# A change to a kernel

A Trainium2 kernel in raw Bass. Each change is traced through the code before it is run; then its result is given, and at the end why.

## The inputs

From the reference program:

~~~python
D_MODEL = 1024
BATCH = 1
SEQ = 256
DEPTH = 2
DEC_BATCH = 8
DEC_SEQ = 4
PAST_LEN = 2048
PAGE_SIZE = 128
N_A_LAYERS = (DEPTH + 1) // 2
N_B_LAYERS = DEPTH // 2
N_VRES = max(N_B_LAYERS - 1, 0)
CHUNK = 128
A_WIDTH = 2 * D_MODEL
A_GROUPS = 8
A_GROUP_DIM = A_WIDTH // A_GROUPS
HEAD_DIM = 64
N_HEADS = D_MODEL // HEAD_DIM
LORA_W = 64
LORA_A = 64
LORA_V = 32
LORA_G = 160
D_FF = 2816
N_EXPERTS = 8
TOP_K = 2
RMS_EPS = 1e-6
LN_EPS = 1e-5
GN_EPS = 64e-5
kernel_name = "gmlp_chunk_rwkv7_hybrid_step"
~~~

The reference program's inputs, by name, type and shape:

~~~text
x_prompt: float32 [1, 256, 1024]
x_sample: float32 [8, 4, 1024]
state_shift: float32 [1, 8, 1024]
state_wkv: float32 [1, 8, 16, 64, 64]
norm_mix_g: float32 [2, 1024]
norm_ffn_g: float32 [2, 1024]
norm_out_g: float32 [1024]
a_w_in: float32 [1, 1024, 4096]
a_b_in: float32 [1, 4096]
a_ln_g: float32 [1, 2048]
a_ln_b: float32 [1, 2048]
a_w_s: float32 [1, 8, 128, 128]
a_b_s: float32 [1, 8, 128]
a_w_out: float32 [1, 2048, 1024]
b_mu: float32 [1, 6, 1024]
b_w_rkv: float32 [1, 3, 1024, 1024]
b_w0: float32 [1, 1024]
b_w1: float32 [1, 1024, 64]
b_w2: float32 [1, 64, 1024]
b_a0: float32 [1, 1024]
b_a1: float32 [1, 1024, 64]
b_a2: float32 [1, 64, 1024]
b_v0: float32 [0, 1024]
b_v1: float32 [0, 1024, 32]
b_v2: float32 [0, 32, 1024]
b_g1: float32 [1, 1024, 160]
b_g2: float32 [1, 160, 1024]
b_k_k: float32 [1, 1024]
b_k_a: float32 [1, 1024]
b_r_k: float32 [1, 16, 64]
b_lnx_g: float32 [1, 1024]
b_lnx_b: float32 [1, 1024]
b_w_out: float32 [1, 1024, 1024]
f_w_gate: float32 [1, 1024, 2816]
f_w_up: float32 [1, 1024, 2816]
f_w_down: float32 [1, 2816, 1024]
m_router: float32 [1, 1024, 8]
m_w_gate: float32 [1, 8, 1024, 2816]
m_w_up: float32 [1, 8, 1024, 2816]
m_w_down: float32 [1, 8, 2816, 1024]
~~~

## The kernel

This version passes the check below. Parts that the changes do not touch are left out, as marked.

~~~python
from contextlib import ExitStack
import concourse.bass as bass
from concourse import mybir
ALU = mybir.AluOpType
ACT = mybir.ActivationFunctionType
AX_X = mybir.AxisListType.X
F32 = mybir.dt.float32
F32R = mybir.dt.float32r
I32 = mybir.dt.int32
U32 = mybir.dt.uint32
P = 128
D, DC = 1024, 8
NP_, NB, NS = 256, 8, 4
SMP = NB * NS
T = NP_ + SMP
TILES = ((0, 128), (128, 128), (256, 32))
AW, AC = 2048, 16
G = 8
FF, FC = 2816, 22
H, HD = 16, 64
LW, LG = 64, 160
E_, CAP = 8, 96
# ... lines 23 to 27 left out
RING = 4
MRING = 8
ARENA = 49328
FRING = 3
HRING = 3
EPIECES = 33
ALL = E_ * EPIECES
def trunk_kernel(nc, a, out):
    with ExitStack() as ctx:
        def sb(name, shape, dt=F32):
            return ctx.enter_context(nc.sbuf_tensor(name, shape, dt))
        def sem(name):
            return ctx.enter_context(nc.semaphore(name))
        banks = [ctx.enter_context(nc.psum_tensor(f"bank{i}", [P, 512], F32)) for i in range(8)]
        xT = sb("xT", [P, DC, T])
# ... lines 43 to 45 left out
        ident = sb("ident", [P, P])
        ones = sb("ones", [P, P])
        halves = sb("halves", [P, P])
        eps = sb("eps", [P, 3])
        rt = sb("rt", [P, T])
        rinv = sb("rinv", [P, T])
        with nc.sbuf_tensor("arena", [P, ARENA], F32) as arena:
# ... lines 53 to 60 left out
            sgF = sbf("sgF", [P, 4, T], F32)
            hfF = sbf("hfF", [P, 4, T], F32)
# ... lines 63 to 81 stand in the diff
        def tokens(off, chunks=DC):
            return view(off, chunks * T, "p (c t) -> p c t", c=chunks)
        def slot(i, pattern, parts=P, n=SLOT, off=0, **kw):
            return view(i * SLOT + off, n, pattern, parts=parts, **kw)
        B = [RING * SLOT + DC * T * k for k in range(10)]
# ... lines 87 to 96 left out
        def vcol(name, c):
            return vec[:, col[name] + c:col[name] + c + 1]
# ... lines 99 to 116 left out
        QR = view(B[4], 2 * DC * T, "p (c r t) -> p c r t", c=DC, r=2)
# ... lines 118 to 159 left out
        h3T = tokens(B[8])
        def eview(off, n, pattern=None, parts=P, **kw):
            return view(off, n, pattern, parts=parts, mem=emem, **kw)
        tri = eview(0, P)
        slots_i = eview(128, CAP)
        exp_i = eview(224, E_)
        rbase = 256
        def rt3(k, dt=F32):
            v_ = eview(rbase + 32 * k, 27, "p (i e) -> p i e", i=3)
            return v_ if dt is F32 else v_.bitcast(dt)
        logit, top, topi, topf = rt3(0), rt3(1), rt3(2, U32), rt3(3)
# ... lines 171 to 176 stand in the diff
            v_tr v_evac v_aggr v_std v_rstd v_norm mix_ready mix_add mix_done ao_ready ffg_ready ffu_ready
            sg_ready hf_ready fd_ready masks memz last_cols last_tr last_rows shift_out xx_ready mx_ready
            lo1_ready lo1_done lo2_ready lo2_done kvr_ready kvr_done kk_raw kk_sq kn_ready kn_root kk_chain
# ... lines 180 to 191 stand in the diff
        w_in = a["a_w_in"][0].rearrange("(k p) n -> p k n", p=P)
# ... lines 193 to 226 left out
        for q in range(4):
            piece([(lambda s: slot(s, "p (k n) -> p k n", k=DC), w[:, :, 256 * q:256 * q + 256])],
                  "wo_ready", 2 * q + 2)
        sums, arrival = [0] * RING, []
# ... lines 231 to 236 stand in the diff
        def f_used(n):
            return ("ffu_ready" if n % 2 else "ffg_ready", n - n % 2 + 2) if n < 22 else ("fd_ready", n - 21)
        def norm_pe(k, sq):
            for c in range(DC):
                nc.tensor.wait_ge(S["sq_ready"], DC * k + c + 1)
                mm = nc.tensor.matmul(banks[6][:, 0:T], ones[:, :], sq[:, c, :],
                                      start=(c == 0), stop=(c == DC - 1))
            mm.then_inc(S["norm_sum"], 1)
        def norm_act(k, sq):
# ... lines 246 to 249 left out
            nc.scalar.activation(rt[:, :], banks[6][:, 0:T], ACT.Sqrt, bias=eps[:, 0:1],
                                 scale=1.0 / D).then_inc(S["rms_ready"], 1)
# ... lines 252 to 290 left out
        def expert_load(sp, rd, g):
            e, i = g // EPIECES, g % EPIECES
            if i < 20:
                w = a["m_w_up" if i % 4 >= 2 else "m_w_gate"][0, e].rearrange("(k p) n -> p k n", p=P)
                src = w[:, 4 * (i % 2):4 * (i % 2) + 4, 512 * (i // 4):512 * (i // 4) + 512]
                dst = ering[:, g % MRING, :].rearrange("p (k n) -> p k n", k=4)
            elif i < 22:
                w = a["m_w_up" if i == 21 else "m_w_gate"][0, e].rearrange("(k p) n -> p k n", p=P)
                src = w[:, :, 2560:FF]
                dst = ering[:, g % MRING, :].rearrange("p (k n) -> p k n", k=DC)
            else:
                src = a["m_w_down"][0].rearrange("e (r p k) n -> (e r) p (k n)", k=2, p=P)[e * 11 + (i - 22)]
# ... lines 303 to 309 stand in the diff
        def q_wait(eng, what, p, nth=0):
            for name, order in (("q_pe", Q_PE), ("q_act", Q_ACT), ("q_dve", Q_DVE)):
# ... lines 312 to 315 left out
        HID_AT = (6, 10, 14, 18, 21, 23)
# ... lines 317 to 323 stand in the diff
            return slice(64 * h2, 64 * h2 + 64)
        def bc(ap, axis, shape):
            return ap.unsqueeze(axis).to_broadcast(shape)
        block = ctx.enter_context(nc.Block())
        @block.sync
        def _(sp):
            sp.dma_start(xtok[:, 0, :], a["x_prompt"][0, 0:128, :]).then_inc(S["x_in"], 16)
            sp.dma_start(xtok[:, 1, :], a["x_prompt"][0, 128:256, :]).then_inc(S["x_in"], 16)
            sp.dma_start(xtok[0:SMP, 2, :], a["x_sample"].rearrange("b t d -> (b t) d")).then_inc(S["x_in"], 16)
            def stream(lo, hi):
                for n in range(lo, hi):
                    if n >= RING:
                        _, name, value = pieces[n - RING]
# ... lines 337 to 347 left out
            for st in steps:
# ... lines 349 to 358 left out
                if st[0] == "q_out":
                    p = st[1]
                    q_wait(sp, "q_oc", p, 1)
# ... lines 362 to 364 left out
            sp.wait_ge(S["st_row"], 2)
            for h2 in range(2):
                sp.dma_start(out["wkv_prompt"][0, 0].rearrange("(c h) i j -> h i c j", h=2)[h2],
                             wkvo[64 * h2:64 * h2 + 64, :, 64 * h2:64 * h2 + 64]).then_inc(S["st_out"], 16)
# ... lines 369 to 392 stand in the diff
            count = [0]
            def step(ins):
                count[0] += 1
                ins.then_inc(S["pool_order"], 1)
                pool.wait_ge(S["pool_order"], count[0])
            step(g.memset(ident[:, :], 0.0))
            g.affine_select(out=ident[:, :], in_=ident[:, :], compare_op=ALU.not_equal, fill=1.0, base=0,
                            pattern=[[-1, P]], channel_multiplier=1).then_inc(S["const"], 1)
            g.memset(ones[:, :], 1.0).then_inc(S["const"], 1)
# ... lines 402 to 409 left out
            g.affine_select(out=wsT, in_=wsT, compare_op=ALU.is_ge, fill=0.0, base=0,
                            pattern=[[0, G], [1, P]], channel_multiplier=-1).then_inc(S["ws_masked"], 1)
# ... lines 412 to 475 left out
            step(g.affine_select(out=tri, in_=tri, compare_op=ALU.is_gt, fill=0.0, base=0,
                                 pattern=[[1, P]], channel_multiplier=-1))
            g.iota(slots_i, pattern=[[1, CAP]], base=0, channel_multiplier=0,
                   allow_small_or_imprecise_dtypes=True).then_inc(S["r_const"], 1)
            g.iota(exp_i, pattern=[[1, E_]], base=0, channel_multiplier=0,
# ... lines 481 to 486 stand in the diff
            for name, n in VEC_ROWS:
                src = a[name]
                flat = {"b_mu": lambda: src.rearrange("a i (c p) -> (a i c) p", p=P),
# ... lines 490 to 501 left out
            for b in range(NB):
                t0 = NP_ + NS * b
# ... lines 504 to 666 left out
            for c in range(DC):
                act.wait_ge(S["gn_yc"], c + 1)
                s_.activation(rkT[:, c, :], yT[:, c, :], ACT.Square).then_inc(S["gn_sq"], 1)
            act.wait_ge(S["st_out"], 32)
            for c in range(DC):
                act.wait_ge(S["gn_var"], c + 1)
                s_.activation(t1T[:, c, :], banks[4 + c % 2][:, 0:T], ACT.Sqrt, bias=eps[:, 2:3], scale=1.0 / HD) \
# ... lines 674 to 708 stand in the diff
                        e_result(rd, e - 1)
                    if i in SILU_AT:
                        q = SILU_AT.index(i)
                        act.wait_ge(S["e_piece"], rd * ALL + g)
                        if not main(rd) or 6 * e + q:
                            act.wait_ge(S["e_he"], rd * 6 * E_ + (6 * e + q))
                        w = 512 if q < 5 else 256
                        s_.activation(sgE[:, 0:w], banks[0][0:CAP, 0:w], ACT.Silu).then_inc(S["e_sg"], 1)
                    if i in HID_AT:
                        q = HID_AT.index(i)
                        nb = 4 if q < 5 else 2
# ... lines 720 to 751 stand in the diff
            dve.wait_ge(S["tr_ready"], 1)
            v.tensor_copy(vec[:, 0:VEC_N], banks[7][:, 0:VEC_N]).then_inc(S["vec_ready"], 1)
            for c in range(DC):
                dve.wait_ge(S["tr_ready"], c + 2)
                v.tensor_copy(xT[:, c, :], banks[c % 2][:, 0:T]).then_inc(S["xt_ready"], 1)
            for hf in range(2):
                dve.wait_ge(S["ws_tr"], hf + 1)
# ... lines 759 to 888 left out
            v.tensor_tensor(QR[:, :, 0, :], QR[:, :, 0, :], dT, ALU.mult).then_inc(S["scaled"], 1)
            dve.wait_ge(S["exp_ready"], 3)
            v.tensor_tensor(aT, aT, t1T, ALU.mult).then_inc(S["scaled"], 1)
# ... lines 892 to 899 left out
            v.tensor_tensor(kT, kT, t1T, ALU.mult).then_inc(S["scaled"], 1)
# ... lines 901 to 903 left out
            v.tensor_tensor(QR[:, :, 1, :], QR[:, :, 1, :], kkT, ALU.mult).then_inc(S["scaled"], 1)
# ... lines 905 to 961 left out
                    v.tensor_copy(XXq[:, :, 1, :], bc(ident[0:SMP, 0:SMP], 1, [SMP, 2, SMP])).then_inc(S["q_dve"], 1)
# ... lines 963 to 988 left out
            for c in range(DC):
# ... lines 990 to 997 left out
                dve.wait_ge(S["r_chain"], 3 * c + 3)
                dve.wait_ge(S["g_ready"], c + 1)
                v.tensor_tensor(yT[:, c, :], banks[6 + c % 2][:, 0:T], yT[:, c, :], ALU.mult).then_inc(S["yg_ready"], 1)
            for c in range(DC):
                dve.wait_ge(S["wo_ready"], c + 1)
                v.tensor_tensor(xT[:, c, :], banks[c % 4][:, 0:T], xT[:, c, :], ALU.add).then_inc(S["xt_ready"], 1)
            norm_dve(3, col["norm_ffn_g"] + 8, tokens(B[8]))
            chain = [3 * DC]
            def link(ins):
# ... lines 1007 to 1013 stand in the diff
                link(v.max(out=top[0:n, i, 0:8], in_=logit[0:n, i, 0:8]))
                v.tensor_tensor(wts[0:n, i, 0:1], top[0:n, i, 1:2], top[0:n, i, 0:1], ALU.subtract).then_inc(S["r_e"], 1)
                link(v.max_index(out=topi[0:n, i, 0:8], in_max=top[0:n, i, 0:8], in_values=logit[0:n, i, 0:8]))
                link(v.tensor_copy(topf[0:n, i, 0:2], topi[0:n, i, 0:2]))
# ... lines 1018 to 1078 stand in the diff
                        e_result(rd, e - 1)
                    if i in MULT_AT:
                        q = MULT_AT.index(i)
                        w = 512 if q < 5 else 256
                        dve.wait_ge(S["e_piece"], rd * ALL + g)
                        dve.wait_ge(S["e_sg"], rd * 6 * E_ + (6 * e + q + 1))
                        if not main(rd) or 6 * e + q >= 2:
                            dve.wait_ge(S["e_htr"], rd * 6 * E_ + (6 * e + q - 1))
                        v.tensor_tensor(hS[:, q % 2, 0:w], banks[1][0:CAP, 0:w], sgE[:, 0:w], ALU.mult) \
                            .then_inc(S["e_he"], 1)
                    if i in HID_AT:
                        q = HID_AT.index(i)
                        nb = 4 if q < 5 else 2
                        dve.wait_ge(S["e_hh"], rd * 6 * E_ + (6 * e + q + 1))
# ... lines 1093 to 1127 stand in the diff
            pe.wait_ge(S["const"], 7)
# ... lines 1129 to 1545 left out
            pe.wait_ge(S["h_ready"], 4 * DC)
            pe.wait_ge(S["router_in"], 16)
            for i, (t0, n) in enumerate(TILES):
# ... lines 1549 to 1551 left out
                mm.then_inc(S["r_logit"], 1)
            for n in range(6):
# ... lines 1554 to 1565 stand in the diff
                    nj = TILES[j][1]
                    lhs = tri[0:n, 0:n] if j == i else ones[0:nj, 0:n]
# ... lines 1568 to 1570 left out
            for j in range(3):
                nj = TILES[j][1]
# ... lines 1573 to 1620 stand in the diff
                    pe.wait_ge(S["e_hl"], rd * 6 * E_ + (6 * e + q - 1))
                for j in range(4 if q < 5 else 2):
                    o = 256 * (j // 2)
                    mm = t.transpose(banks[6 + q % 2][:, CAP * j:CAP * j + CAP], hS[:, q % 2, o + j % 2:o + 256:2],
# ... lines 1625 to 1642 stand in the diff
                        b, w = ((i % 4) // 2, 512) if i < 20 else (i - 20, 256)
                        w2 = [x[:, g % HRING, :].rearrange("p (k n) -> p k n", k=kn) for x in (wH, wL)]
                        for k in range(kn):
                            kk = kn * half + k
                            mm = product(banks[b][0:CAP, 0:w], [x[:, kk, o:o + CAP] for x in (xgH, xgL)],
                                         [x[:, k, :] for x in w2], kk == 0, kk == DC - 1)
                    else:
                        r = i - 22
                        pe.wait_ge(S["e_hl"], rd * 6 * E_ + (6 * e + r // 2 + 1))
                        w2 = [x[:, g % HRING, :].rearrange("p (k n) -> p k n", k=2) for x in (wH, wL)]
                        for k in range(2):
                            for hf in range(2):
                                mm = product(banks[4 + hf][0:CAP, :], [x[:, 2 * r + k, :] for x in (hH, hL)],
                                             [x[:, k, 512 * hf:512 * hf + 512] for x in w2],
                                             i == 22 and k == 0, i == 32 and k == 1)
# ... lines 1658 to 1691 stand in the diff
    import numpy as np
# ... lines 1693 to 1706 left out
~~~

## The check

Each version is built for the chip and then run in the instruction-level simulator with its race detector on. The run must end, and the outputs must be finite and agree with the reference within bounds. A version can fail by a data race, a semaphore race, a deadlock, NaN or inf, wrong values, a read of memory that it has not written, or a refusal by the build. The simulator fills memory that was never written with NaN and refuses most reads of bytes that still belong to an earlier tile.

## Change 1, to the kernel above

~~~diff
--- before.py
+++ after.py
@@ -63,19 +63,23 @@
         ering = sb("ering", [P, MRING, SLOT])
         wH = sb("wH", [P, HRING, SLOT], F32R)
         wL = sb("wL", [P, HRING, SLOT], F32R)
+        with nc.sbuf_tensor("hrow", [P, 3, D], F32) as hrow:
+            pass
+        hH, hL = [sb(name, [P, FC, CAP], F32R) for name in ("hH", "hL")]
+        with nc.sbuf_tensor("ytk", [P, 3, 2, D], F32) as ytk:
+            pass
+        xrow = sb("xrow", [P, 2, D])[0:CAP]
         xgH, xgL = [sb(name, [P, DC, 2 * CAP], F32R) for name in ("xgH", "xgL")]
-        hH, hL = [sb(name, [P, FC, CAP], F32R) for name in ("hH", "hL")]
-        htH = sb("htH", [P, 3, D], F32R)
-        yH = sb("yH", [P, D], F32R)[0:CAP]
+        ytk_rest = sb("ytk_rest", [P, D])
+        emem = sb("emem", [P, 1024])
+        xtk = sb("xtk", [P, 3, D])
+        yS = sb("yS", [P, D])
         sgE = sb("sgE", [P, 512])[0:CAP]
-        emem = sb("emem", [P, 1024])
-        htL = sb("htL", [P, 3, D], F32R)
-        yL = sb("yL", [P, D], F32R)[0:CAP]
-        Sx = sb("Sx", [P, 3, 2 * CAP], F32R)
-        GT = sb("GT", [P, T], F32R)[0:CAP]
+        outg = sb("outg", [P, D])
         hS = sb("hS", [P, 2, 512])[0:CAP]
-        gS = sb("gS", [P, 4])[0:CAP]
-        ytok = ering[:, 0:2, :].rearrange("p a n -> p (a n)")[:, 0:3 * D].rearrange("p (i n) -> p i n", i=3)
+        Sx = sb("Sx", [P, 3, 2 * CAP])
+        Dh = nc.dram_tensor("token_rows", (T, D), F32, kind="Internal").ap()
+        Dy = nc.dram_tensor("expert_rows", (E_ * CAP + 1, D), F32, kind="Internal").ap()
         def view(off, n, pattern=None, parts=P, mem=None, **kw):
             v = (arena if mem is None else mem)[0:parts, off:off + n]
             return v.rearrange(pattern, **kw) if pattern else v
@@ -171,6 +175,13 @@
         oh1, gate, chosen, place, wts = rt3(4), rt3(5), rt3(6), rt3(7), rt3(8)
         most = eview(rbase + 300, 2)
         most_i = eview(rbase + 302, 1).bitcast(I32)
+        tokid = eview(rbase + 304, 3)
+        pk = eview(rbase + 308, 6, "p (i k) -> p i k", i=3)
+        pk1, pk2, pk3 = [eview(rbase + 316 + 8 * k, 6, "p (i k) -> p i k", i=3) for k in range(3)]
+        ci = eview(rbase + 340, 6, "p (i k) -> p i k", i=3).bitcast(I32)
+        ixi = eview(rbase + 348, E_).bitcast(I32)
+        ost = eview(rbase + 356, 9, "p (k i) -> p k i", k=3)
+        psel = eview(rbase + 368, 48, "p (i k e) -> p i k e", i=3, k=2)
         S = {}
         for name in """const pool_order vec_in x_in ws_in wsS_in router_in vec_ready tr_ready xt_ready sq_ready
             norm_sum rms_ready rinv_ready h_ready f_hi f_lo f_xh f_xl ws_tr ws_copied ws_masked z_ready gelu_done
@@ -180,12 +191,11 @@
             rk_ready rb_ready bon_ready scan_ready pc_ready tk_tr tk_act tk_dve sc_ready ms_ready xt0_ready
             xt_tr x0_ready t1_ready t1_done x_ready x_done w1_ready w1_done u_ready u_done s_ready s_scaled
             s_done y_ready y_done st_tr st_row st_out nat_in q_vx q_ux q_out gn_mean gn_yc gn_sq gn_var
-            gn_root g_ready yg_ready wo_ready r_const r_logit r_chain r_exp r_e r_sel r_pos r_most r_gate
-            h_tr h_act h_dve e_sx e_xg e_xga e_xgd e_piece e_hi e_lo e_sg e_he e_htr e_hh e_hl e_gtr e_gv e_ya e_yd
-            e_sc e_xt o_iota chunkv_out y_out q_pe q_act q_dve exp_ready scaled rows_in""".split():
+            gn_root g_ready yg_ready wo_ready r_const zero_out outg_in r_logit r_chain r_exp r_e r_sel r_pos r_most xtk_dve
+            h_tr h_act h_dve e_sx e_ix e_it e_rows e_xtr e_xga e_xgd e_piece e_hi e_lo e_sg e_he e_htr e_hh e_hl e_ya e_yd
+            e_yout hrow_out c_chain c_idx c_in c_add o_next o_std chunkv_out y_out q_pe q_act q_dve exp_ready scaled rows_in""".split():
             S[name] = sem(name)
-        landed = [sem(f"landed{i}") for i in range(RING)]
-        eland = [sem(f"expert_landed{i}") for i in range(MRING)]
+        landed = [sem(f"landed{i}") for i in range(MRING)]
         pieces = []
         def piece(loads, sem_name, value):
             pieces.append((loads, sem_name, value))
@@ -231,6 +241,7 @@
         for n, (loads, _, _) in enumerate(pieces):
             sums[n % RING] += 16 * len(loads)
             arrival.append(sums[n % RING])
+        dense = sums + [0] * (MRING - RING)
         F_GU, FPIECES = 24, 38
         def f_words(n):
             return SLOT if n < 22 else 11 * P
@@ -303,7 +314,7 @@
                 dst = ering[:, g % MRING, :]
             if not main(rd) or g >= MRING:
                 sp.wait_ge(S["e_lo"], rd * ALL + (g - MRING + 1))
-            sp.dma_start(dst, src).then_inc(eland[g % MRING], 16)
+            sp.dma_start(dst, src).then_inc(landed[g % MRING], 16)
         Q_PE = ("q_score", "q_score", "q_s0t", "q_xtr", "q_qs", "q_t1", "q_xt2", "q_w1r", "q_u", "q_y", "q_st", "q_otr")
         Q_ACT = ("q_s0", "q_s0", "q_x", "q_w1t", "q_t1c", "q_w1", "q_uc", "q_yc", "q_oc", "q_oc")
         Q_DVE = ("q_ms", "q_ms", "q_xt0", "q_xt0", "q_xt2c", "q_stm", "q_stm", "q_send")
@@ -317,7 +328,6 @@
         TRANSPOSE_AT = (5, 9, 13, 17, 20, 22)
         GATE_AT = (0, 4, 8, 12, 16, 20)
         UP_AT = (2, 6, 10, 14, 18, 21)
-        XB = (2, 3, 6, 7)
         def main(rd):
             return isinstance(rd, int)
         def hrows(h2):
@@ -369,24 +379,34 @@
             stream(len(pieces) - 1, len(pieces))
             sp.wait_ge(S["wo_ready"], DC)
             sp.wait_ge(S["yg_ready"], DC)
-            for g in range(ALL):
-                expert_load(sp, 0, g)
+            def y_store(rd, e):
+                sp.wait_ge(S["e_ya"], rd * E_ + (e + 1))
+                sp.wait_ge(S["e_yd"], rd * E_ + (e + 1))
+                sp.dma_start(Dy[CAP * e:CAP * e + CAP, :], yS[0:CAP, :]).then_inc(S["e_yout"], 16)
+            def e_round(rd):
+                for g in range(ALL):
+                    if g > EPIECES and g % EPIECES == 12:
+                        y_store(rd, g // EPIECES - 1)
+                    expert_load(sp, rd, g)
+                y_store(rd, E_ - 1)
+            for i, (t0, n) in enumerate(TILES):
+                sp.wait_ge(S["h_act"], i + 1)
+                sp.wait_ge(S["h_dve"], i + 1)
+                sp.dma_start(Dh[t0:t0 + n, :], hrow[0:n, i, :]).then_inc(S["hrow_out"], 16)
+            e_round(0)
             sp.wait_ge(S["r_most"], 2)
             with sp.If(sp.value_load(most_i[0:1, 0:1], min_val=0, max_val=T) > CAP):
                 with sp.Fori(0, 2) as ps:
-                    for g in range(ALL):
-                        expert_load(sp, ps + 1, g)
-            for n in range(6):
-                sp.wait_ge(S["h_act" if n % 2 == 0 else "h_dve"], 6 + n // 2 + 1)
-                i, q = n // 2, n % 2
+                    e_round(ps + 1)
+            for i, (t0, n) in enumerate(TILES):
+                sp.wait_ge(S["h_dve"], 3 + i + 1)
                 dst = out["y_sample"].rearrange("b t d -> (b t) d") if i == 2 else out["y_prompt"][0, P * i:P * i + P, :]
-                sp.dma_start(dst[:, 512 * q:512 * q + 512], ytok[0:TILES[i][1], i, 512 * q:512 * q + 512]) \
-                    .then_inc(S["y_out"], 16)
+                sp.dma_start(dst, ytk[0:n, i, 0, :]).then_inc(S["y_out"], 16)
             sp.wait_ge(S["chunkv_out"], 16)
             sp.wait_ge(S["shift_out"], 32)
             sp.wait_ge(S["q_out"], 16 * 2 * DC)
             sp.wait_ge(S["st_out"], 32)
-            sp.wait_ge(S["y_out"], 16 * 6)
+            sp.wait_ge(S["y_out"], 16 * 3)
         @block.gpsimd
         def _(pool):
             g = nc.gpsimd
@@ -481,6 +501,39 @@
                    allow_small_or_imprecise_dtypes=True).then_inc(S["r_const"], 1)
             g.memset(chosen, 0.0).then_inc(S["r_const"], 1)
             g.memset(place, 0.0).then_inc(S["r_const"], 1)
+            for i in range(3):
+                g.iota(tokid[:, i:i + 1], pattern=[[0, 1]], base=P * i, channel_multiplier=1,
+                       allow_small_or_imprecise_dtypes=True).then_inc(S["r_const"], 1)
+            g.memset(pk, 0.0).then_inc(S["r_const"], 1)
+            g.memset(topf, 0.0).then_inc(S["r_const"], 1)
+            step(g.memset(yS[0:1, :], 0.0))
+            pool.dma_start(Dy[E_ * CAP:E_ * CAP + 1, :], yS[0:1, :]).then_inc(S["zero_out"], 16)
+            pool.dma_start(outg[:, :], a["norm_out_g"].rearrange("(o n) -> o n", o=1).to_broadcast([P, D])) \
+                .then_inc(S["outg_in"], 16)
+            pool.wait_ge(S["zero_out"], 16)
+            pool.wait_ge(S["hrow_out"], 48)
+            def e_round(rd):
+                for e in range(E_):
+                    pool.wait_ge(S["e_it"], rd * E_ + (e + 1))
+                    if not main(rd) or e >= 2:
+                        pool.wait_ge(S["e_xtr"], rd * 2 * E_ + 2 * (e - 1))
+                    g.indirect_dma_start(out=xrow[:, e % 2, :], out_offset=None, in_=Dh[:, :],
+                                         in_offset=bass.IndirectOffsetOnAxis(ap=ixi[0:CAP, e:e + 1], axis=0)) \
+                        .then_inc(S["e_rows"], 16)
+                pool.wait_ge(S["c_idx"], rd + 1)
+                pool.wait_ge(S["e_yout"], rd * 16 * E_ + 16 * E_)
+                pool.wait_ge(S["e_piece"], rd * ALL + ALL)
+                for i, (_, n) in enumerate(TILES):
+                    for k in range(2):
+                        g.indirect_dma_start(out=ytk[0:n, i, k, :], out_offset=None, in_=Dy[:, :],
+                                             in_offset=bass.IndirectOffsetOnAxis(ap=ci[0:n, i, k:k + 1], axis=0)) \
+                            .then_inc(S["c_in"], 16)
+            e_round(0)
+            pool.wait_ge(S["r_most"], 2)
+            with pool.If(pool.value_load(most_i[0:1, 0:1], min_val=0, max_val=T) > CAP):
+                with pool.Fori(0, 2) as ps:
+                    pool.wait_ge(S["c_add"], ps * 6 + 6)
+                    e_round(ps + 1)
         @block.scalar
         def _(act):
             at = 0
@@ -674,35 +727,41 @@
                     .then_inc(S["gn_root"], 1)
             act.wait_ge(S["q_out"], 16 * 2 * DC)
             norm_act(3, tokens(B[9]))
-            for n in range(6):
+            for n in range(0, 6, 2):
                 act.wait_ge(S["h_tr"], n + 1)
                 i, q = n // 2, n % 2
                 rows = TILES[i][1]
-                s_.activation(htH[0:rows, i, 512 * q:512 * q + 512], banks[2 + n % 4][0:rows, :], ACT.Copy) \
+                s_.activation(hrow[0:rows, i, 512 * q:512 * q + 512], banks[2 + n % 4][0:rows, :], ACT.Copy) \
                     .then_inc(S["h_act"], 1)
             act.wait_ge(S["r_e"], 3)
             for i, (_, n) in enumerate(TILES):
                 s_.activation(wts[0:n, i, 1:2], wts[0:n, i, 0:1], ACT.Exp).then_inc(S["r_exp"], 1)
             def e_w_high(rd, g):
-                act.wait_ge(eland[g % MRING], rd * (16 * ALL // MRING) + 16 * (g // MRING + 1))
+                act.wait_ge(landed[g % MRING], dense[g % MRING] + rd * (16 * ALL // MRING) + 16 * (g // MRING + 1))
                 if not (main(rd) and g < HRING):
                     act.wait_ge(S["e_piece"], rd * ALL + (g - HRING + 1))
                 s_.activation(wH[:, g % HRING, :], ering[:, g % MRING, :], ACT.Copy).then_inc(S["e_hi"], 1)
-            def e_x_high(rd, pair):
-                for j in range(4):
-                    act.wait_ge(S["e_xg"], rd * 16 + (4 * pair + j + 1))
-                    s_.activation(xgH[:, 2 * j:2 * j + 2, :], banks[XB[j]][:, 0:4 * CAP].rearrange("p (c s) -> p c s", c=2),
+            def e_x_high(rd, e):
+                for j in range(2):
+                    act.wait_ge(S["e_xtr"], rd * 2 * E_ + (2 * e + j + 1))
+                    s_.activation(xgH[:, 4 * j:4 * j + 4, CAP * (e % 2):CAP * (e % 2) + CAP],
+                                  banks[2 + j][:, 0:4 * CAP].rearrange("p (c s) -> p c s", c=4),
                                   ACT.Copy).then_inc(S["e_xga"], 1)
             def e_result(rd, e):
                 act.wait_ge(S["e_piece"], rd * ALL + (e + 1) * EPIECES)
-                act.wait_ge(S["e_gv"], rd * E_ + (e + 1))
-                for hf in range(2):
-                    s_.activation(yH[:, 512 * hf:512 * hf + 512], banks[4 + hf][0:CAP, :], ACT.Copy,
-                                  scale=gS[:, 0:1]).then_inc(S["e_ya"], 1)
+                if not main(rd) or e:
+                    act.wait_ge(S["e_yout"], rd * 16 * E_ + 16 * e)
+                s_.activation(yS[0:CAP, 0:512], banks[4][0:CAP, :], ACT.Copy).then_inc(S["e_ya"], 1)
+            for n in range(0, 6, 2):
+                act.wait_ge(S["h_tr"], 6 + n + 1)
+                i, q = n // 2, n % 2
+                rows = TILES[i][1]
+                s_.activation(xtk[0:rows, i, 512 * q:512 * q + 512], banks[4 + n % 4][0:rows, :], ACT.Copy) \
+                    .then_inc(S["h_act"], 1)
             def e_round(rd):
                 e_w_high(rd, 0)
+                e_w_high(rd, 1)
                 e_x_high(rd, 0)
-                e_w_high(rd, 1)
                 for g in range(ALL):
                     e, i = g // EPIECES, g % EPIECES
                     if i == 0 and e:
@@ -720,32 +779,24 @@
                         act.wait_ge(S["e_htr"], rd * 6 * E_ + (6 * e + q + 1))
                         s_.activation(hH[:, 4 * q:4 * q + nb, :], banks[6 + q % 2][:, 0:nb * CAP]
                                       .rearrange("p (j s) -> p j s", j=nb), ACT.Copy).then_inc(S["e_hh"], 1)
-                    if i == 15:
-                        act.wait_ge(S["e_gtr"], rd * E_ + (e + 1))
-                        s_.activation(GT, banks[2][0:CAP, 0:T], ACT.Copy)
-                        s_.activation(gS[:, 0:1], banks[3][0:CAP, 0:1], ACT.Copy).then_inc(S["e_gv"], 1)
-                    if i == 27 and e % 2 and e < E_ - 1:
-                        e_x_high(rd, e // 2 + 1)
+                    if i == 27 and e < E_ - 1:
+                        e_x_high(rd, e + 1)
                     if g + 2 < ALL:
                         e_w_high(rd, g + 2)
                 e_result(rd, E_ - 1)
             e_round(0)
             with act.If(act.value_load(most_i[0:1, 0:1], min_val=0, max_val=T) > CAP):
                 with act.Fori(0, 2) as ps:
+                    act.wait_ge(S["c_add"], ps * 6 + 6)
                     e_round(ps + 1)
-                act.wait_ge(S["e_xt"], DC * 3 * E_)
-            sq = tokens(B[9])
-            for c in range(DC):
-                act.wait_ge(S["e_xt"], DC * (E_ - 1) + c + 1)
-                s_.activation(sq[:, c, :], xT[:, c, :], ACT.Square).then_inc(S["sq_ready"], 1)
-            act.wait_ge(S["norm_sum"], 5)
-            s_.activation(rt[:, :], banks[0][:, 0:T], ACT.Sqrt, bias=eps[:, 0:1], scale=1.0 / D).then_inc(S["rms_ready"], 1)
-            for n in range(0, 6, 2):
-                act.wait_ge(S["h_tr"], 6 + n + 1)
-                i, q = n // 2, n % 2
-                rows = TILES[i][1]
-                s_.activation(ytok[0:rows, i, 512 * q:512 * q + 512], banks[2 + n % 4][0:rows, :], ACT.Copy) \
-                    .then_inc(S["h_act"], 1)
+                act.wait_ge(S["c_add"], 18)
+            for i, (_, n) in enumerate(TILES):
+                act.wait_ge(S["c_add"], 2 * i + 2)
+                s_.activation(ytk[0:n, i, 1, :], xtk[0:n, i, :], ACT.Square, accum_out=ost[0:n, 0, i:i + 1]) \
+                    .then_inc(S["o_std"], 1)
+                act.wait_ge(S["o_std"], 2 * i + 1)
+                s_.activation(ost[0:n, 1, i:i + 1], ost[0:n, 0, i:i + 1], ACT.Sqrt, bias=eps[0:n, 0:1], scale=1.0 / D) \
+                    .then_inc(S["o_std"], 1)
         @block.vector
         def _(dve):
             v = nc.vector
@@ -1007,7 +1058,7 @@
                 chain[0] += 1
                 ins.then_inc(S["r_chain"], 1)
                 dve.wait_ge(S["r_chain"], chain[0])
-            dve.wait_ge(S["r_const"], 4)
+            dve.wait_ge(S["r_const"], 9)
             for i, (_, n) in enumerate(TILES):
                 dve.wait_ge(S["r_logit"], 3)
                 link(v.tensor_copy(logit[0:n, i, 0:8], banks[i // 2][0:n, 8 * i:8 * i + 8]))
@@ -1018,61 +1069,87 @@
                 link(v.tensor_scalar(oh1[0:n, i, 0:8], exp_i[0:n, :], topf[0:n, i, 0:1], None, ALU.is_equal))
                 v.scalar_tensor_tensor(out=chosen[0:n, i, 0:8], in0=exp_i[0:n, :], scalar=topf[0:n, i, 1:2],
                                        in1=oh1[0:n, i, 0:8], op0=ALU.is_equal, op1=ALU.add).then_inc(S["r_sel"], 1)
-            for n in range(6):
-                dve.wait_ge(S["h_act"], n + 1)
+            for n in range(1, 6, 2):
+                dve.wait_ge(S["h_tr"], n + 1)
                 i, q = n // 2, n % 2
                 rows = TILES[i][1]
-                v.tensor_tensor(htL[0:rows, i, 512 * q:512 * q + 512], banks[2 + n % 4][0:rows, :],
-                                htH[0:rows, i, 512 * q:512 * q + 512].bitcast(F32), ALU.subtract).then_inc(S["h_dve"], 1)
+                v.tensor_copy(hrow[0:rows, i, 512 * q:512 * q + 512], banks[2 + n % 4][0:rows, :]).then_inc(S["h_dve"], 1)
             dve.wait_ge(S["r_pos"], 1)
             for i, (_, n) in enumerate(TILES):
                 link(v.tensor_copy(place[0:n, i, 0:8], banks[1][0:n, 32 + 8 * i:40 + 8 * i]))
+            def e_slots(rd, e):
+                if not main(rd) or e >= 2:
+                    dve.wait_ge(S["e_ix"], rd * E_ + (e - 1))
+                o = CAP * (e % 2)
+                for i, (_, n) in enumerate(TILES):
+                    v.tensor_scalar(Sx[0:n, i, o:o + CAP], slots_i[0:n, :], place[0:n, i, e:e + 1],
+                                    chosen[0:n, i, e:e + 1], ALU.is_equal, ALU.mult).then_inc(S["e_sx"], 1)
+            def e_index(rd, e):
+                dve.wait_ge(S["e_ix"], rd * E_ + (e + 1))
+                v.tensor_copy(ixi[0:CAP, e:e + 1], banks[3][0:CAP, 500:501]).then_inc(S["e_it"], 1)
+            e_slots(0, 0)
             v.reduce_max(most[:, 0:1], banks[1][:, 64:72], AX_X).then_inc(S["r_most"], 1)
+            e_index(0, 0)
             dve.wait_ge(S["r_most"], 1)
             v.tensor_copy(most_i, most[:, 0:1]).then_inc(S["r_most"], 1)
-            def e_slots(rd, pair):
-                if not main(rd) or pair:
-                    dve.wait_ge(S["e_gtr"], rd * E_ + 2 * pair)
-                for i, (_, n) in enumerate(TILES):
-                    for j in range(2):
-                        e = 2 * pair + j
-                        v.tensor_scalar(Sx[0:n, i, CAP * j:CAP * j + CAP], slots_i[0:n, :], place[0:n, i, e:e + 1],
-                                        chosen[0:n, i, e:e + 1], ALU.is_equal, ALU.mult).then_inc(S["e_sx"], 1)
             def e_w_low(rd, g):
                 dve.wait_ge(S["e_hi"], rd * ALL + (g + 1))
                 v.tensor_tensor(wL[:, g % HRING, :], ering[:, g % MRING, :], wH[:, g % HRING, :].bitcast(F32),
                                 ALU.subtract).then_inc(S["e_lo"], 1)
-            def e_x_low(rd, pair):
-                for j in range(4):
-                    dve.wait_ge(S["e_xga"], rd * 16 + (4 * pair + j + 1))
-                    v.tensor_tensor(xgL[:, 2 * j:2 * j + 2, :],
-                                    banks[XB[j]][:, 0:4 * CAP].rearrange("p (c s) -> p c s", c=2),
-                                    xgH[:, 2 * j:2 * j + 2, :].bitcast(F32), ALU.subtract).then_inc(S["e_xgd"], 1)
+            def e_x_low(rd, e):
+                for j in range(2):
+                    dve.wait_ge(S["e_xga"], rd * 2 * E_ + (2 * e + j + 1))
+                    o = CAP * (e % 2)
+                    v.tensor_tensor(xgL[:, 4 * j:4 * j + 4, o:o + CAP],
+                                    banks[2 + j][:, 0:4 * CAP].rearrange("p (c s) -> p c s", c=4),
+                                    xgH[:, 4 * j:4 * j + 4, o:o + CAP].bitcast(F32), ALU.subtract).then_inc(S["e_xgd"], 1)
             def e_result(rd, e):
-                dve.wait_ge(S["e_gv"], rd * E_ + (e + 1))
-                for hf in range(2):
-                    dve.wait_ge(S["e_ya"], rd * 2 * E_ + (2 * e + hf + 1))
-                    v.scalar_tensor_tensor(out=yL[:, 512 * hf:512 * hf + 512], in0=banks[4 + hf][0:CAP, :],
-                                           scalar=gS[:, 0:1], in1=yH[:, 512 * hf:512 * hf + 512].bitcast(F32),
-                                           op0=ALU.mult, op1=ALU.subtract).then_inc(S["e_yd"], 1)
-            def e_add(rd, e, c):
-                dve.wait_ge(S["e_sc"], rd * DC * E_ + (e * DC + c + 1))
-                v.tensor_tensor(xT[:, c, :], banks[2 + c % 2][:, 0:T], xT[:, c, :], ALU.add).then_inc(S["e_xt"], 1)
+                dve.wait_ge(S["e_piece"], rd * ALL + (e + 1) * EPIECES)
+                if not main(rd) or e:
+                    dve.wait_ge(S["e_yout"], rd * 16 * E_ + 16 * e)
+                v.tensor_copy(yS[0:CAP, 512:1024], banks[5][0:CAP, :]).then_inc(S["e_yd"], 1)
+            def c_index(rd):
+                v.tensor_scalar(pk1, pk, 0.0, None, ALU.is_ge).then_inc(S["c_chain"], 1)
+                dve.wait_ge(S["c_chain"], rd * 4 + 1)
+                v.scalar_tensor_tensor(out=pk2, in0=pk, scalar=float(CAP), in1=pk1, op0=ALU.is_lt, op1=ALU.mult) \
+                    .then_inc(S["c_chain"], 1)
+                v.scalar_tensor_tensor(out=pk3, in0=topf[:, :, 0:2], scalar=float(CAP), in1=pk, op0=ALU.mult,
+                                       op1=ALU.add).then_inc(S["c_chain"], 1)
+                dve.wait_ge(S["c_chain"], rd * 4 + 3)
+                v.scalar_tensor_tensor(out=pk1, in0=pk3, scalar=float(-E_ * CAP), in1=pk2, op0=ALU.add, op1=ALU.mult) \
+                    .then_inc(S["c_chain"], 1)
+                dve.wait_ge(S["c_chain"], rd * 4 + 4)
+                v.tensor_scalar(ci, pk1, float(E_ * CAP), None, ALU.add).then_inc(S["c_idx"], 1)
+            def combine(rd):
+                for i, (_, n) in enumerate(TILES):
+                    for k in range(2):
+                        dve.wait_ge(S["c_in"], rd * 96 + 96)
+                        if k:
+                            dve.wait_ge(S["c_add"], rd * 6 + (2 * i + 1))
+                        v.scalar_tensor_tensor(out=xtk[0:n, i, :], in0=ytk[0:n, i, k, :], scalar=wts[0:n, i, 3 + k:4 + k],
+                                               in1=xtk[0:n, i, :], op0=ALU.mult, op1=ALU.add).then_inc(S["c_add"], 1)
             for i, (_, n) in enumerate(TILES):
                 dve.wait_ge(S["r_exp"], 3)
                 link(v.tensor_scalar(wts[0:n, i, 2:3], wts[0:n, i, 1:2], 1.0, None, ALU.add))
                 link(v.reciprocal(wts[0:n, i, 3:4], wts[0:n, i, 2:3]))
                 link(v.tensor_tensor(wts[0:n, i, 4:5], wts[0:n, i, 1:2], wts[0:n, i, 3:4], ALU.mult))
-                link(v.tensor_scalar(oh1[0:n, i, 0:8], oh1[0:n, i, 0:8], wts[0:n, i, 3:4], None, ALU.mult))
-                link(v.tensor_scalar(gate[0:n, i, 0:8], exp_i[0:n, :], topf[0:n, i, 1:2], wts[0:n, i, 4:5],
-                                     ALU.is_equal, ALU.mult))
-                v.tensor_tensor(gate[0:n, i, 0:8], gate[0:n, i, 0:8], oh1[0:n, i, 0:8], ALU.add).then_inc(S["r_gate"], 1)
-            dve.wait_ge(S["r_gate"], 3)
+                for k in range(2):
+                    link(v.scalar_tensor_tensor(out=psel[0:n, i, k, :], in0=exp_i[0:n, :], scalar=topf[0:n, i, k:k + 1],
+                                                in1=place[0:n, i, 0:8], op0=ALU.is_equal, op1=ALU.mult,
+                                                accum_out=pk[0:n, i, k:k + 1]))
+            for n in range(1, 6, 2):
+                dve.wait_ge(S["h_tr"], 6 + n + 1)
+                i, q = n // 2, n % 2
+                rows = TILES[i][1]
+                v.tensor_copy(xtk[0:rows, i, 512 * q:512 * q + 512], banks[4 + n % 4][0:rows, :]).then_inc(S["xtk_dve"], 1)
             def e_round(rd):
-                e_slots(rd, 0)
+                if not main(rd):
+                    e_slots(rd, 0)
+                    e_index(rd, 0)
                 e_w_low(rd, 0)
+                e_w_low(rd, 1)
                 e_x_low(rd, 0)
-                e_w_low(rd, 1)
+                c_index(rd)
                 for g in range(ALL):
                     e, i = g // EPIECES, g % EPIECES
                     if i == 0 and e:
@@ -1093,35 +1170,31 @@
                         v.tensor_tensor(hL[:, 4 * q:4 * q + nb, :], banks[6 + q % 2][:, 0:nb * CAP]
                                         .rearrange("p (j s) -> p j s", j=nb), hH[:, 4 * q:4 * q + nb, :].bitcast(F32),
                                         ALU.subtract).then_inc(S["e_hl"], 1)
-                    if e and 5 <= i < 13:
-                        e_add(rd, e - 1, i - 5)
-                    if i == 22 and e % 2 and e < E_ - 1:
-                        e_slots(rd, e // 2 + 1)
-                    if i == 27 and e % 2 and e < E_ - 1:
-                        e_x_low(rd, e // 2 + 1)
+                    if i == 5 and e < E_ - 1:
+                        e_slots(rd, e + 1)
+                    if i == 9 and e < E_ - 1:
+                        e_index(rd, e + 1)
+                    if i == 27 and e < E_ - 1:
+                        e_x_low(rd, e + 1)
                     if g + 2 < ALL:
                         e_w_low(rd, g + 2)
                 e_result(rd, E_ - 1)
-                for c in range(DC):
-                    e_add(rd, E_ - 1, c)
+                combine(rd)
             e_round(0)
             with dve.If(dve.value_load(most_i[0:1, 0:1], min_val=0, max_val=T) > CAP):
                 with dve.Fori(0, 2) as ps:
-                    dve.wait_ge(S["e_gtr"], ps * E_ + E_)
-                    v.tensor_scalar(slots_i, slots_i, float(CAP), None, ALU.add).then_inc(S["o_iota"], 1)
-                    dve.wait_ge(S["o_iota"], ps + 1)
+                    dve.wait_ge(S["c_add"], ps * 6 + 6)
+                    dve.wait_ge(S["c_in"], ps * 96 + 96)
+                    v.tensor_scalar(place, place, float(-CAP), None, ALU.add).then_inc(S["o_next"], 1)
+                    v.tensor_scalar(pk, pk, float(-CAP), None, ALU.add).then_inc(S["o_next"], 1)
+                    dve.wait_ge(S["o_next"], 2 * ps + 2)
                     e_round(ps + 1)
-            v.wait_ge(S["rms_ready"], 5)
-            v.reciprocal(rinv[:, :], rt[:, :]).then_inc(S["rinv_ready"], 1)
-            v.wait_ge(S["rinv_ready"], 5)
-            for c in range(DC):
-                v.scalar_tensor_tensor(out=h3T[:, c, :], in0=xT[:, c, :], scalar=vcol("norm_out_g", c), in1=rinv[:, :],
-                                       op0=ALU.mult, op1=ALU.mult).then_inc(S["h_ready"], 1)
-            for n in range(1, 6, 2):
-                dve.wait_ge(S["h_tr"], 6 + n + 1)
-                i, q = n // 2, n % 2
-                rows = TILES[i][1]
-                v.tensor_copy(ytok[0:rows, i, 512 * q:512 * q + 512], banks[2 + n % 4][0:rows, :]).then_inc(S["h_dve"], 1)
+            dve.wait_ge(S["outg_in"], 16)
+            for i, (_, n) in enumerate(TILES):
+                dve.wait_ge(S["o_std"], 2 * i + 2)
+                link(v.reciprocal(ost[0:n, 2, i:i + 1], ost[0:n, 1, i:i + 1]))
+                v.scalar_tensor_tensor(out=ytk[0:n, i, 0, :], in0=xtk[0:n, i, :], scalar=ost[0:n, 2, i:i + 1],
+                                       in1=outg[0:n, :], op0=ALU.mult, op1=ALU.mult).then_inc(S["h_dve"], 1)
         @block.tensor
         def _(pe):
             t = nc.tensor
@@ -1554,12 +1627,12 @@
                 i, q = n // 2, n % 2
                 t0, rows = TILES[i]
                 if n >= 4:
-                    pe.wait_ge(S["h_dve"], n - 3)
+                    pe.wait_ge(S["h_act" if n % 2 == 0 else "h_dve"], 1)
                 for j in range(4):
                     mm = t.transpose(banks[2 + n % 4][0:rows, P * j:P * j + P], h3T[:, 4 * q + j, t0:t0 + rows], ident[:, :])
                 mm.then_inc(S["h_tr"], 1)
             pe.wait_ge(S["r_sel"], 3)
-            pe.wait_ge(S["r_const"], 4)
+            pe.wait_ge(S["r_const"], 9)
             first = True
             for i, (_, n) in enumerate(TILES):
                 for j in range(i + 1):
@@ -1573,48 +1646,36 @@
                 mm = t.matmul(banks[1][:, 64:72], ones[0:nj, :], chosen[0:nj, j, 0:8], start=False, stop=(j == 2),
                               skip_group_check=True)
             mm.then_inc(S["r_pos"], 1)
-            pe.wait_ge(S["h_act"], 6)
-            pe.wait_ge(S["h_dve"], 6)
-            pe.wait_ge(S["r_most"], 2)
-            def e_gather(rd, pair):
-                pe.wait_ge(S["e_sx"], rd * 6 * (E_ // 2) + 6 * (pair + 1))
-                if pair:
-                    pe.wait_ge(S["e_hl"], rd * 6 * E_ + 6 * 2 * pair)
-                    pe.wait_ge(S["e_gv"], rd * E_ + 2 * pair)
+            pe.wait_ge(S["h_act"], 3)
+            pe.wait_ge(S["h_dve"], 3)
+            def e_index(rd, e):
+                pe.wait_ge(S["e_sx"], rd * 3 * E_ + 3 * (e + 1))
+                o = CAP * (e % 2)
+                for i, (_, rows) in enumerate(TILES):
+                    mm = t.matmul(banks[3][0:CAP, 500:501], Sx[0:rows, i, o:o + CAP], tokid[0:rows, i:i + 1],
+                                  start=(i == 0), stop=(i == 2))
+                mm.then_inc(S["e_ix"], 1)
+            e_index(0, 0)
+            for n in range(6):
+                i, q = n // 2, n % 2
+                t0, rows = TILES[i]
+                if n >= 4:
+                    pe.wait_ge(S["h_act"] if n % 2 == 0 else S["xtk_dve"], 4 if n % 2 == 0 else 1)
                 for j in range(4):
-                    for k in range(2):
-                        c = 2 * j + k
-                        for i, (_, rows) in enumerate(TILES):
-                            for m, ht in enumerate((htH, htL)):
-                                mm = t.matmul(banks[XB[j]][:, 2 * CAP * k:2 * CAP * k + 2 * CAP],
-                                              ht[0:rows, i, P * c:P * c + P], Sx[0:rows, i, :],
-                                              start=(k == 0 and i == 0 and m == 0), stop=(i == 2 and m == 1),
-                                              skip_group_check=True)
-                    mm.then_inc(S["e_xg"], 1)
+                    mm = t.transpose(banks[4 + n % 4][0:rows, P * j:P * j + P], xT[:, 4 * q + j, t0:t0 + rows], ident[:, :])
+                mm.then_inc(S["h_tr"], 1)
+            def e_tokens(rd, e):
+                pe.wait_ge(S["e_rows"], rd * 16 * E_ + 16 * (e + 1))
+                for c in range(DC):
+                    mm = t.transpose(banks[2 + c // 4][:, CAP * (c % 4):CAP * (c % 4) + CAP],
+                                     xrow[:, e % 2, P * c:P * c + P], ident[0:CAP, 0:CAP])
+                    if c % 4 == 3:
+                        mm.then_inc(S["e_xtr"], 1)
             def product(dst, lhs, rhs, start, stop):
                 for m, (l, r) in enumerate(((0, 0), (0, 1), (1, 0))):
                     mm = t.matmul(dst, lhs[l], rhs[r], start=(start and m == 0), stop=(stop and m == 2),
                                   skip_group_check=True)
                 return mm
-            def e_gates(rd, e):
-                if not main(rd) or e:
-                    pe.wait_ge(S["e_xt"], rd * DC * E_ + e * DC)
-                o = CAP * (e % 2)
-                for i, (t0, rows) in enumerate(TILES):
-                    t.transpose(banks[2][0:CAP, t0:t0 + rows], Sx[0:rows, i, o:o + CAP].bitcast(F32), ident[0:rows, 0:rows])
-                for i, (t0, rows) in enumerate(TILES):
-                    mm = t.matmul(banks[3][0:CAP, 0:1], Sx[0:rows, i, o:o + CAP].bitcast(F32), gate[0:rows, i, e:e + 1],
-                                  start=(i == 0), stop=(i == 2))
-                mm.then_inc(S["e_gtr"], 1)
-            def e_scatter(rd, e, c):
-                if c == 0:
-                    pe.wait_ge(S["e_yd"], rd * 2 * E_ + 2 * (e + 1))
-                    pe.wait_ge(S["e_gv"], rd * E_ + (e + 1))
-                if c >= 2:
-                    pe.wait_ge(S["e_xt"], rd * DC * E_ + (e * DC + c - 1))
-                t.matmul(banks[2 + c % 2][:, 0:T], yH[:, P * c:P * c + P], GT, start=True, stop=False)
-                t.matmul(banks[2 + c % 2][:, 0:T], yL[:, P * c:P * c + P], GT, start=False, stop=True) \
-                    .then_inc(S["e_sc"], 1)
             def e_hidden(rd, e, q):
                 pe.wait_ge(S["e_he"], rd * 6 * E_ + (6 * e + q + 1))
                 if not main(rd) or 6 * e + q >= 2:
@@ -1625,18 +1686,21 @@
                                      ident[0:CAP, 0:CAP])
                 mm.then_inc(S["e_htr"], 1)
             def e_round(rd):
-                e_gather(rd, 0)
+                if not main(rd):
+                    e_index(rd, 0)
+                e_tokens(rd, 0)
                 for g in range(ALL):
                     e, i = g // EPIECES, g % EPIECES
                     o = CAP * (e % 2)
-                    if i == 0 and e % 2 == 0:
-                        pe.wait_ge(S["e_xgd"], rd * 16 + 4 * (e // 2 + 1))
+                    if i == 0:
+                        pe.wait_ge(S["e_xgd"], rd * 2 * E_ + 2 * (e + 1))
                     if i in GATE_AT and (not main(rd) or e or i):
                         pe.wait_ge(S["e_sg"], rd * 6 * E_ + (6 * e + GATE_AT.index(i)))
                     if i in UP_AT and (not main(rd) or e or i > 2):
                         pe.wait_ge(S["e_he"], rd * 6 * E_ + (6 * e + UP_AT.index(i)))
                     if i == 22 and (not main(rd) or e):
-                        pe.wait_ge(S["e_yd"], rd * 2 * E_ + 2 * e)
+                        pe.wait_ge(S["e_ya"], rd * E_ + e)
+                        pe.wait_ge(S["e_yd"], rd * E_ + e)
                     pe.wait_ge(S["e_lo"], rd * ALL + (g + 1))
                     if i < 22:
                         kn, half = (4, i % 2) if i < 20 else (DC, 0)
@@ -1658,34 +1722,17 @@
                     mm.then_inc(S["e_piece"], 1)
                     if i in TRANSPOSE_AT:
                         e_hidden(rd, e, TRANSPOSE_AT.index(i))
-                    if e and 3 <= i < 11:
-                        e_scatter(rd, e - 1, i - 3)
-                    if i == 13:
-                        e_gates(rd, e)
-                    if i == 24 and e % 2 and e < E_ - 1:
-                        e_gather(rd, e // 2 + 1)
-                for c in range(DC):
-                    e_scatter(rd, E_ - 1, c)
+                    if i == 6 and e < E_ - 1:
+                        e_index(rd, e + 1)
+                    if i == 25 and e < E_ - 1:
+                        e_tokens(rd, e + 1)
+            pe.wait_ge(S["h_act"], 6)
+            pe.wait_ge(S["xtk_dve"], 3)
+            pe.wait_ge(S["r_most"], 2)
             e_round(0)
             with pe.If(pe.value_load(most_i[0:1, 0:1], min_val=0, max_val=T) > CAP):
                 with pe.Fori(0, 2) as ps:
-                    pe.wait_ge(S["e_xt"], ps * DC * E_ + DC * E_)
                     e_round(ps + 1)
-                pe.wait_ge(S["e_xt"], DC * 3 * E_)
-            sq = tokens(B[9])
-            for c in range(DC):
-                pe.wait_ge(S["sq_ready"], DC * 4 + c + 1)
-                mm = t.matmul(banks[0][:, 0:T], ones[:, :], sq[:, c, :], start=(c == 0), stop=(c == DC - 1))
-            mm.then_inc(S["norm_sum"], 1)
-            pe.wait_ge(S["h_ready"], 5 * DC)
-            for n in range(6):
-                i, q = n // 2, n % 2
-                t0, rows = TILES[i]
-                if n >= 4:
-                    pe.wait_ge(S["h_act" if n % 2 == 0 else "h_dve"], 6 + (n - 4) // 2 + 1)
-                for j in range(4):
-                    mm = t.transpose(banks[2 + n % 4][0:rows, P * j:P * j + P], h3T[:, 4 * q + j, t0:t0 + rows], ident[:, :])
-                mm.then_inc(S["h_tr"], 1)
 OUTS = {"y_prompt": (1, NP_, D), "y_sample": (NB, NS, D), "chunk_v": (1, NB, NS, AW), "shift_prompt": (1, 1, D),
         "wkv_prompt": (1, 1, H, HD, HD), "shift_sample": (1, NB, D), "wkv_sample": (1, NB, H, HD, HD)}
 def kernel(**inputs):
~~~

### Trace

1. Hunks in order.
 - Allocations: `hrow` laid under `hH, hL`; `ytk` laid under `xrow, xgH, xgL, ytk_rest`; new `xtk`, `yS`, `outg`; `emem` moved; `Sx` becomes F32; DRAM `Dh`, `Dy`.
 - `emem` views: `tokid`, `pk`, `pk1..3`, `ci`, `ixi`, `ost`, `psel`.
 - Semaphores: `eland` merged into `landed`, with base `dense`; new `e_ix`, `e_it`, `e_rows`, `e_xtr`, `e_yout`, `c_*`, `xtk_dve`, `hrow_out`.
 - SP: stores of `hrow`, `yS` and the final rows. Pool: constants, zero row, `outg`, indirect gathers.
 - ACT and DVE: copies to `hrow` and `xtk`, one-expert token split, `e_result` to `yS`, `combine`, row-wise norm. PE: `e_index` in bank 3 column 500, x transposes in banks 4 to 7, `e_tokens` in banks 2 and 3.

2. `emem` views. `rbase` = 256. Relative offsets are tokid 304-306, pk 308-313, pk1..3 316-337, ci 340-345, ixi 348-355, ost 356-364, psel 368-415. `rt3(8)` ends at 282 and `most_i` is 302. All are disjoint and below 1024.

3. `r_const`: two iotas plus `chosen` and `place` give 4; three `tokid` iotas, `pk` and `topf` give 9. Both waits ask 9. `topf[:, :, 0:2]` is read on all partitions, and the memset covers partitions 32 to 127 of tile 2.

4. Overlay of `ytk`: 3*2*1024 = 6144 words. Beneath lie xrow 2048 + xgH 1536 + xgL 1536 + ytk_rest 1024 = 6144, an exact cover. The gathers into `ytk` wait `e_piece` at ALL, so PE has finished with xrow, xgH and xgL. In an overflow round, Pool, ACT and DVE wait `c_add` at 6 before they write there again. Closed.

5. Overlay of `hrow` by `hH, hL`: 3072 words under 4224. Can ACT write `hH` before the store has read `hrow`? The first `hH` write follows `e_htr`, thus `e_rows`, thus Pool's `pool.wait_ge(S["hrow_out"], 48)`. Closed.

6. What did `hrow` itself land on? The allocator is a stack, since `with nc.sbuf_tensor("hrow", ...): pass` relies on it, and the big tensors are created after the `arena` block has closed, so they sit over the arena. SLOT is 2048 words: a gate piece is 4*512 and a down piece is 2*1024. Words from the arena's start:
 - ering 8*2048: 0 to 16384.
 - wH 3*2048: to 22528. wL: to 28672.
 - `hrow` therefore starts at 28672 and ends at 31744.
 The arena view `h3T = tokens(B[8])` has `B[8]` = 4*2048 + 2304*8 = 26624, and spans 2304 words, to 28928. So `hrow[:, 0, 0:256]` shares words 28672 to 28927 with `h3T`. Chunk 7 of `h3T` is 28640 to 28927, so tokens 32 to 287 of chunk 7 lie under `hrow` columns 0 to 255 of tile 0.

7. Is `h3T` dead when `hrow` is written? PE makes the six transposes from `h3T[:, 4 * q + j, t0:t0 + rows]`. Trip n=0 (q=0) reads chunks 0 to 3 into bank 2 and raises `h_tr` to 1. ACT then waits only `act.wait_ge(S["h_tr"], n + 1)` with n=0, value 1, and writes `hrow[0:128, 0, 0:512]`, words 28672 to 29183. PE trip n=1 reads chunks 4 to 7, tokens 0 to 127; its j=3 read covers words 28640 to 28767, of which 28672 to 28767 are in ACT's write. Trip n=3 reads chunk 7 for tokens 128 to 255, words 28768 to 28895, and n=5 reads 28896 to 28927. PE waits before trips 4 and 5 are for bank reuse; they do not hold ACT behind n=1, 3 or 5. Nothing orders ACT's write after those reads.

8. Was this present before? The old code put `htH` after wL, xgH, xgL, hH and hL, at 28672 + 3072 + 4224 = 35968, clear of `h3T`. What then sat at 28672 was `xgH`, written only after the gathers, which need all the transposes. The reordering creates the overlap. Lines 53 to 60 are left out; the base assumed is the arena's start, because about 47000 words would not fit above a 49328-word arena.

9. Is the data also at risk? If ACT's copy precedes trip n=3, the transposed h of chunk 7 for tokens 128 to 255 becomes another token's row data, so wrong values could follow. The unordered pair exists on every schedule.

10. Index path. `e_slots(e)` waits `e_ix` at e-1, which frees its parity of `Sx`. `e_index(e+1)` writes bank 3 at i=6, after PE's i=0 wait on `e_xgd`, so ACT and DVE have left bank 3. `e_tokens(e+1)` at i=25 waits `e_rows`, which follows `e_it`, so column 500 has been read. Closed.

11. Slots. `place` counts strictly earlier tokens, as `slots_i` starts at 0. `ci` = 96*expert + place when 0 <= pk < 96, otherwise 768, the zero row that was stored before any gather. Weights `wts` 3 and 4 match k = 0 and 1.

12. x transposes use banks 4,5,6,7,4,5. Trip 4 waits `h_act` 4, trip 5 waits `xtk_dve` 1. ACT and DVE reach those copies without needing later PE work, so there is no cycle. `h_act` totals 6, `xtk_dve` 3, `h_dve` 6; the consumers match.

13. `yS` reuse: at expert e both writers wait `e_yout` at 16*e, and store e has not been issued before both `e_ya` and `e_yd` reach e+1, so the full count belongs to the earlier stores. Closed.

14. Early writes by Pool to `yS` (43136) and `outg` (44672), and `emem` moved to 39040, also lie over the arena. Which arena views reach there, and Pool's preceding waits, are in omitted lines; this stays undecided.

15. Weighing: the index, combine and semaphore arithmetic holds. The write of `hrow` columns 0 to 255 over chunk 7 of `h3T`, gated only by `h_tr` 1 while PE still reads it in trips 1, 3 and 5, is unordered. The forecast is a data race in SBUF, met before any wrong output is compared.

Verdict before the run: it fails with a data race (chance of passing: 17 in 100).

### Result

The version failed with a data race.

~~~text
RaceCondition: Single-core race (core 0)
WRITE(hrow) without proper synchronization with prior op READ(arena) which is PE instruction #3922, but this WRITE is only synchronized with PE instructions through #3918.
Prior Instruction I-14974 :  PE Matmult out=[dt.float32@bank3_set+384:[[512, 128], [1, 128]]] in=[dt.float32@ident_set:[[128, 128], [1, 128]], dt.float32@arena_set+28640:[[49328, 128], [1, 128]]] start_tensor_calc=True stop_tensor_calc=True is_transpose=True tile_size=(128, 128) tile_position=(0, 0)  update:S[h_tr]++1
Current Instruction I-3245 : ACT Activation wait:S[h_tr]>=1 out=[dt.float32@hrow_set:[[3072, 128], [1, 512]]] in=[dt.float32@bank2_set:[[512, 128], [1, 512]], 0, 1, 0] func=ActivationFunctionType.Copy  update:S[h_act]++1
~~~

## Trying a fix

Step 7 found this fault: I-3245 is ACT's first `hrow` write, waiting `h_tr` >= 1. PE #3922, I-14974, reads `arena` at 28640 into bank 3 and raises `h_tr` afterwards. Since trips 4 and 5 need early evacuation, relocation to 35968 is safer than a later wait.

~~~diff
--- before.py
+++ after.py
@@ -64,7 +64,7 @@
         wH = sb("wH", [P, HRING, SLOT], F32R)
         wL = sb("wL", [P, HRING, SLOT], F32R)
-        with nc.sbuf_tensor("hrow", [P, 3, D], F32) as hrow:
+        hH, hL = [sb(name, [P, FC, CAP], F32R) for name in ("hH", "hL")]
+        with nc.sbuf_tensor("hrow_pad", [P, 3, D], F32), nc.sbuf_tensor("hrow", [P, 3, D], F32) as hrow:
             pass
-        hH, hL = [sb(name, [P, FC, CAP], F32R) for name in ("hH", "hL")]
         with nc.sbuf_tensor("ytk", [P, 3, 2, D], F32) as ytk:
             pass
~~~

After `hH, hL` end at 32896, a 3072-word pad puts `hrow` at 35968 to 39040, the old `htH` range, clear of `h3T`. Later `xgH`, `xgL` and `ytk` writes follow Pool's `hrow_out` wait, and neither space nor counts grow. The remaining risk is a hidden second fault: Pool's early writes to `emem`, `yS` and `outg` rest on omitted waits, and the new gather and combine path has not yet run. Passing is somewhat likelier than not. Chance of passing: 64 in 100.

The patched version passed the check.

The run confirms that moving `hrow` ends the race and that no second one follows in this check; it did not run on a chip. The patch cures the fault without adding any wait. It gives up the overlay of `hrow` by `hH, hL` for one by `xgH`, `xgL` and `ytk_rest`. The exact offset 35968 rests on left-out lines. A pad of 256 words under `hH, hL` would also clear `h3T`; that is untested.

## Why change 1 failed

The rule: where a buffer is laid over a view still in use, the shared words may be overwritten only after the last read of their old contents. The old kernel was protected by placement, not by a wait.

A chip would be harmed (not run). The Trainium skill's architecture page calls unsynchronised access to the same memory a real hazard. One error is certain: trip 4 waits `h_act` 1, so trip 5 reads words 28896 to 28927 after ACT has overwritten them.

The trace in hindsight. The forecast before the change was right; steps 6 and 7 decided it. Step 15 is false where it says the write "while PE still reads it in trips 1, 3 and 5, is unordered". Trips 1 and 3 are unordered, but `pe.wait_ge(S["h_act" if n % 2 == 0 else "h_dve"], 1)` at n=4 puts trip 5 after ACT's first write, so the sample tokens' chunk 7 is read wrong on every schedule. Step 9 considered only trip n=3 and missed this. Step 8's start of the overlay rested on left-out lines; the result makes it likely. Step 14 also rested on left-out lines; the patched version keeps those placements, and its pass settles them for the simulator only.

To carry over. When a change reorders buffers that reuse an earlier arena, compute each new buffer's word range against the arena views still being read. Where they overlap, check that the first write to the shared words is ordered after their last such read, not only after the filling of the PSUM bank it copies.
